# A change to a kernel

A Trainium2 kernel in Tile. Each change is traced through the code before it is run; then its result is given, and at the end why.

## The inputs

From the reference program:

~~~python
D_MODEL = 1024
BATCH = 1
SEQ = 256
DEPTH = 2
GRID_W = 64
HEAD_DIM = 64
POOL_WIDTH = D_MODEL // 4
POOL_WINDOWS = (2, 4, 8, 16)
POOL_GROUP = POOL_WIDTH // len(POOL_WINDOWS)
RWKV_WIDTH = D_MODEL // 4
RWKV_HEADS = RWKV_WIDTH // HEAD_DIM
DECAY_LORA = 32
AAA_LORA = 32
GATE_LORA = 64
GN_EPS = 64e-5
RWKV_IN = 3 * RWKV_WIDTH + 2 * DECAY_LORA + 2 * AAA_LORA + GATE_LORA
ATTN_WIDTH = D_MODEL // 2
ATTN_HEADS = ATTN_WIDTH // HEAD_DIM
ATTN_KV_HEADS = ATTN_HEADS // 4
ATTN_KV_WIDTH = ATTN_KV_HEADS * HEAD_DIM
Q_BLOCK = 128
ROPE_THETA = 10000.0
QK_EPS = 1e-6
IN_WIDTH = POOL_WIDTH + RWKV_IN + ATTN_WIDTH + 2 * ATTN_KV_WIDTH
N_GROUPS = 4
EXPERTS_PER_GROUP = 8
N_EXPERTS = N_GROUPS * EXPERTS_PER_GROUP
TOP_K = 2
EXPERT_HIDDEN = D_MODEL // 2
MOE_BLOCK = 256
DEEPNORM_ALPHA = float((2 * DEPTH) ** 0.25)
DEEPNORM_BETA = float((8 * DEPTH) ** -0.25)
LN_EPS = 1e-5
kernel_name = "hybrid_pool_rwkv7_axialgqa_hiermoe_encoder"
~~~

The reference program's inputs, by name, type and shape:

~~~text
x: float32 [1, 256, 1024]
w_in: float32 [2, 1024, 1984]
mu_prev: float32 [2, 960]
mu_next: float32 [2, 960]
pool_w: float32 [2, 4, 64, 64]
pool_scale: float32 [2, 256]
rw_w0: float32 [2, 2, 256]
rw_w_up: float32 [2, 2, 32, 256]
rw_a0: float32 [2, 2, 256]
rw_a_up: float32 [2, 2, 32, 256]
rw_g_up: float32 [2, 64, 256]
rw_k_k: float32 [2, 256]
rw_k_a: float32 [2, 256]
rw_r_k: float32 [2, 4, 64]
rw_gn_g: float32 [2, 256]
rw_gn_b: float32 [2, 256]
q_norm: float32 [2, 64]
k_norm: float32 [2, 64]
w_o: float32 [2, 1024, 1024]
ln1_g: float32 [2, 1024]
ln1_b: float32 [2, 1024]
router_group: float32 [2, 1024, 4]
router_group_b: float32 [2, 4]
router_expert: float32 [2, 1024, 32]
router_expert_b: float32 [2, 32]
exp_gate: float32 [2, 32, 1024, 512]
exp_up: float32 [2, 32, 1024, 512]
exp_down: float32 [2, 32, 512, 1024]
ln2_g: float32 [2, 1024]
ln2_b: float32 [2, 1024]
~~~

## The kernel

This version passes the check below. Parts that the changes do not touch are left out, as marked.

~~~python
import math
from contextlib import ExitStack
import concourse.bass as bass
import concourse.tile as tile
from concourse import mybir
from concourse._compat import with_exitstack
F32 = mybir.dt.float32
I32 = mybir.dt.int32
U32 = mybir.dt.uint32
AF = mybir.ActivationFunctionType
OP = mybir.AluOpType
AX = mybir.AxisListType
DEPTH = 2
T = 256
D = 1024
HD = 64
NE = 32
CH = 64
ALPHA = float((2 * DEPTH) ** 0.25)
KAPPA = math.exp(-0.5)
LN_EPS = 1e-5
GN_EPS = 64e-5
QK_EPS = 1e-6
NCP = 36
C_UP = NCP
C_GUP = C_UP + 512
C_PW = C_GUP + 256
C_RT = C_PW + 128
C_BR = C_RT + 320
C_LN = C_BR + 40 + 256
C_TOT = C_LN + 32
K_ID, K_BLK, K_TRI, K_AM = 0, 128, 256, 384
K_LN = K_AM + 256
K_L16 = K_LN + 32
K_I32 = K_L16 + 128
K_BM = K_I32 + 32
K_IOTA = K_BM + 2
K_COS = K_IOTA + 64
K_SIN = K_COS + 128
K_RC = K_SIN + 128
K_TOT = K_RC + 512
PLAN = [1, 0, 1, 1, 3, 0, 1, 2, 0, 0, 1, 1, 1, 2, 1, 0, 1, 1, 0, 0, 1, 2, 2, 0, 1, 2, 0, 2, 0, 0, 0, 0, 4, 0, 1, 2, 3, 1, 0, 1, 1, 0, 0, 4, 0, 0, 1, 0, 0, 2, 0, 1, 1, 1, 1, 1, 2, 0, 2, 3]
CUT = 0
RING = 4
RING2 = 3
SETS_SIG = "sigmoid_and_others"
SETS_EXP = "natural_log_exp_and_others"
SETS_SILU = "silu_and_others"
@with_exitstack
def tile_encoder(ctx: ExitStack, tc: tile.TileContext, x_tok, x_t, w_a0, w_a1, w_b0, w_b1, w_o,
                 cols, ln_rows, consts, e_gate, e_up, e_down, out):
    nc = tc.nc
    V, A, G, PE = nc.vector, nc.scalar, nc.gpsimd, nc.tensor
    PSUM = bass.MemoryType.PSUM
    cp = ctx.enter_context(tc.tile_pool(name="const", bufs=1))
    wp = ctx.enter_context(tc.tile_pool(name="ring", bufs=RING))
    xp = ctx.enter_context(tc.tile_pool(name="x", bufs=2))
    ctx.enter_context(tc.manual_schedule())
    def x8(name):
        return xp.tile([128, 2, D], F32, name=name, tag="x8", bufs=2)
    def x8t(name):
        return xp.tile([128, 8, T], F32, name=name, tag="x8", bufs=2)
    def ring(src, n=4096):
        w = wp.tile([128, 4096], F32, name="w", tag="w", bufs=RING)
        nc.sync.dma_start(out=w[:, :n], in_=src)
        return w[:, :n]
    def load_cols(l, eng=None):
        t_ = cp.tile([128, C_TOT], F32, name="ly", tag="ly", bufs=1)
        (eng or nc.sync).dma_start(out=t_, in_=cols[l])
        return t_
# ... lines 71 to 73 left out
    P = load_cols(0, nc.scalar)
    kc = cp.tile([128, K_TOT], F32, name="kc")
    wa1 = ring(w_a1[0])
    nc.scalar.dma_start(out=kc, in_=consts)
    x = x8("x")
    ident = kc[:, K_ID:K_ID + 128]
    blk = kc[:, K_BLK:K_BLK + 128]
    tri = kc[:, K_TRI:K_TRI + 128]
    amask = [kc[:, K_AM + 128 * d:K_AM + 128 * d + 128] for d in range(2)]
    lmask = kc[:, K_LN:K_LN + 32]
    m16 = [kc[:, K_L16 + 64 * d:K_L16 + 64 * d + 64] for d in range(2)]
    eye32 = kc[:, K_I32:K_I32 + 32]
    bsel = kc[:, K_BM:K_BM + 2]
    iota = kc[:, K_IOTA:K_IOTA + 64]
    cosc = kc[:, K_COS:K_COS + 128].rearrange("p (i d) -> p i d", i=2)
    sinc = kc[:, K_SIN:K_SIN + 128].rearrange("p (i d) -> p i d", i=2)
    rcnt = kc[:, K_RC:K_RC + 512].rearrange("p (j t) -> p j t", j=2)
    A.preload_act_table_set(SETS_SIG)
    zero = cp.tile([128, 512], mybir.dt.bfloat16, name="zero")
    G.memset(zero, 0.0)
    eps = cp.tile([128, 6], F32, name="eps")
    for n, v in enumerate((LN_EPS, GN_EPS, QK_EPS, 16.0 * math.log(2.0), -0.5, 1.0)):
        G.memset(eps[:, n:n + 1], v)
    smask = cp.tile([128, 512], F32, name="smask")
    G.memset(smask, 1.0)
    G.memset(smask.rearrange("p (c t) -> p c t", t=64)[:, :, 0:1], 0.0)
    ones = cp.tile([128, 128], F32, name="ones")
    G.memset(ones, 1.0)
    TTf = []
    for d in range(2):
        t_ = cp.tile([128, 8, 64], F32, name=f"TTf{d}")
        G.memset(t_, 0.0)
        TTf.append(t_)
    eye64 = cp.tile([128, 64], F32, name="eye64")
    lnc = cp.tile([128, 376], F32, name="lnc")
    lnc = {"rt": lnc[:, 0:320].rearrange("p (k e) -> p k e", k=8), "br": lnc[:, 320:360],
           "g2": lnc[:, 360:368], "b2": lnc[:, 368:376]}
    def clear(ps):
        PE.matmul(ps, lhsT=zero[:, 0:128], rhs=zero, start=True, stop=False, skip_group_check=True)
    def acc(ps, lhsT, rhs):
        PE.matmul(ps, lhsT=lhsT, rhs=rhs, start=False, stop=True, skip_group_check=True)
    def mm(ps, lhsT, rhs, start=True, stop=True, pos=None):
        if pos is None:
            PE.matmul(ps, lhsT=lhsT, rhs=rhs, start=start, stop=stop)
        else:
            PE.matmul(ps, lhsT=lhsT, rhs=rhs, start=start, stop=stop, tile_position=pos)
    def rsqrt_act(dst, src, bias, scale=1.0):
        A.activation(dst, src, AF.Ln, bias=bias, scale=scale)
        A.activation(dst, dst, AF.Exp, scale=-0.5)
    def half(h2):
        return slice(64 * h2, 64 * h2 + 64)
    def quad(q4):
        return slice(32 * q4, 32 * q4 + 32)
    def ln_core(pool, v, i):
        st = pool.tile([128, 2, 6], F32, name="lnst", tag="lnst", bufs=2)
        for h in range(2):
            V.bn_stats(st[:, h], v[:, i, 512 * h:512 * h + 512])
        mv = pool.tile([128, 5], F32, name="lnmv", tag="lnmv", bufs=2)
        V.bn_aggr(mv[:, 0:2], st)
        V.tensor_scalar(mv[:, 2:3], mv[:, 1:2], LN_EPS, None, op0=OP.add)
        G.tensor_tensor(mv[:, 3:4], mv[:, 2:3], eps[:, 4:5], op=OP.pow)
        V.scalar_tensor_tensor(mv[:, 4:5], mv[:, 0:1], -1.0, mv[:, 3:4], op0=OP.mult, op1=OP.mult)
        A.activation(v[:, i, 512:], v[:, i, 512:], AF.Identity, scale=mv[:, 3:4], bias=mv[:, 4:5])
        V.tensor_scalar(v[:, i, 0:512], v[:, i, 0:512], mv[:, 0:1], mv[:, 3:4], op0=OP.subtract, op1=OP.mult)
    def mixer(mix, pr, P, lnc, x, xT, wA0, wA1, wB0, wB1, wo):
        def s2(shape, name):
            return mix.tile(shape, F32, name=name, tag="r", bufs=16)
        def s4(shape, name):
            return mix.tile(shape, F32, name=name, tag="s4", bufs=6)
        def s1(shape, name):
            return mix.tile(shape, F32, name=name, tag="s1", bufs=6)
        def c2(shape, name):
            return mix.tile(shape, F32, name=name, tag="c2", bufs=6)
        def tiny(shape, name, bufs=1):
            return mix.tile(shape, F32, name=name, tag=name, bufs=bufs)
        def bank(name):
            return pr.tile([128, 512], F32, name=name, tag="r", bufs=5)
        def bankc(name):
            return pr.tile([128, 512], F32, name=name, tag="c", bufs=3)
        def col(n, rows=128):
            return P[0:rows, n:n + 1]
        def proj(bk, w, off, rows=128):
            ps = bk("pj")[0:rows, 0:256]
            for k in range(8):
                mm(ps, w[:, k, off:off + rows], xT[:, k], start=(k == 0), stop=(k == 7))
            return ps
        c0 = tiny([128, 8], "c0")
        kac = tiny([128, 2], "kac")
        def shift(ps, dst, m, rows=128):
            A.activation(dst, ps, AF.Copy, scale=c0[0:rows, m:m + 1])
            V.scalar_tensor_tensor(dst[:, 1:], ps[:, :T - 1], col(m, rows), dst[:, 1:], op0=OP.mult, op1=OP.add)
            V.scalar_tensor_tensor(dst[:, :T - 1], ps[:, 1:], col(8 + m, rows), dst[:, :T - 1],
                                   op0=OP.mult, op1=OP.add)
        ypl = tiny([128, 2, T], "ypl")
        oT = tiny([128, 4, T], "oT")
        def side():
            PW = T + 16
            dts = []
            for j in range(2):
                u = tiny([128, PW], "pu")
                G.memset(u[:, 0:8], 0.0)
                G.memset(u[:, PW - 8:PW], 0.0)
                ps = bankc("pj")[:, 0:256]
                for k in range(8):
                    mm(ps, wB0[:, k, 128 * j:128 * j + 128], xT[:, k], start=(k == 0), stop=(k == 7))
                    if k == 3:
                        yield
                A.copy(u[:, 8:8 + T], ps)
                sa = tiny([128, PW], "psa")
                sbb = tiny([128, PW], "psb")
                G.tensor_tensor(sa[:, 1:PW], u[:, 0:PW - 1], u[:, 1:PW], op=OP.add)
                if j == 0:
                    G.tensor_tensor(sbb[64:128, 8:8 + T], sa[64:128, 7:7 + T], sa[64:128, 9:9 + T], op=OP.add)
                    G.tensor_copy(sbb[0:64, 8:8 + T], sa[0:64, 8:8 + T])
                else:
                    G.tensor_tensor(sbb[:, 2:PW - 1], sa[:, 1:PW - 2], sa[:, 3:PW], op=OP.add)
                    G.tensor_tensor(sa[:, 4:PW - 3], sbb[:, 2:PW - 5], sbb[:, 6:PW - 1], op=OP.add)
                    G.tensor_tensor(sbb[64:128, 8:8 + T], sa[64:128, 4:4 + T], sa[64:128, 12:12 + T], op=OP.add)
                    G.tensor_copy(sbb[0:64, 8:8 + T], sa[0:64, 8:8 + T])
                dt_ = tiny([128, T], "pd", 2)
                G.tensor_tensor(dt_, sbb[:, 8:8 + T], rcnt[:, j], op=OP.mult)
                G.tensor_tensor(dt_, dt_, u[:, 8:8 + T], op=OP.subtract)
                dts.append(dt_)
                yield
            qn_b = P[:, C_BR + 40:C_BR + 40 + 256].rearrange("p (a d) -> p a d", a=4)
            def trig(tab, n, name):
                t_ = tiny([128, 2, 64], name)
                G.tensor_tensor(t_, tab, qn_b[:, n:n + 1].to_broadcast([128, 2, 64]), op=OP.mult)
                return t_
            gck, gsk, gcq, gsq = trig(cosc, 2, "gck"), trig(sinc, 3, "gsk"), trig(cosc, 0, "gcq"), trig(sinc, 1, "gsq")
            def rope(ps, nh, gc, gs, i, name):
                p4 = ps.rearrange("p (h d) -> p h d", h=nh)
                o = c2([128, nh, 64], name)
                t2 = c2([128, nh, 64], name + "t")
                V.tensor_tensor(o, p4, gc[:, i:i + 1].to_broadcast([128, nh, 64]), op=OP.mult)
                for hf in range(2):
                    V.tensor_tensor(t2[:, :, 32 * hf:32 * hf + 32], p4[:, :, 32 - 32 * hf:64 - 32 * hf],
                                    gs[:, i:i + 1, 32 * hf:32 * hf + 32].to_broadcast([128, nh, 32]), op=OP.mult)
                G.tensor_tensor(o, o, t2, op=OP.add)
                return o
            def rms(ps, nh, name):
                sq_ = c2([128, nh, 64], name + "q")
                A.activation(sq_.rearrange("p h d -> p (h d)"), ps, AF.Square)
                ss = tiny([128, nh], name + "s", 2)
                V.tensor_reduce(ss, sq_, axis=AX.X, op=OP.add)
                rsqrt_act(ss, ss, eps[:, 2:3], scale=1.0 / HD)
                return ss
# ... lines 221 to 237 left out
            def q_tr(i):
                pt = bankc("pqt")
                for a in range(4):
                    PE.transpose(pt[:, 128 * a:128 * a + 128], qrs[i][:, 128 * a:128 * a + 128], ident)
                A.copy(qT[:, :, 128 * i:128 * i + 128], pt.rearrange("p (a t) -> p a t", a=4))
            for i in range(2):
# ... lines 244 to 250 left out
                rq.append(r_)
                qrs.append(rope(ps, 8, gcq, gsq, i, "qr").rearrange("p h d -> p (h d)"))
                yield
                if i == 0:
                    pkt = bankc("pkt")
                    for n in range(2):
                        PE.transpose(pkt[:, 128 * n:128 * n + 128], krs[n].rearrange("p h d -> p (h d)"), ident)
                    A.copy(kT, pkt[:, 0:256])
                    yield
            for j in range(2):
                ps = bankc("pl")
                for g in range(2):
                    mm(ps[half(g), 0:T], P[half(g), C_PW + 64 * j:C_PW + 64 * j + 64], dts[j][half(g)])
                A.activation(ypl[:, j], ps[:, 0:T], AF.Copy, scale=col(34 + j))
            yield
            q_tr(0)
            yield
            q_tr(1)
            yield
            rt = P[:, C_RT:C_RT + 320].rearrange("p (k e) -> p k e", k=8)
            rtb = c2([128, 8, 40], "rtb")
            def lcol(m):
                return P[:, C_LN + 8 * m:C_LN + 8 * m + 8].rearrange("p (k e) -> p k e", e=1).to_broadcast([128, 8, 40])
            G.tensor_tensor(lnc["rt"], rt, lcol(0), op=OP.mult)
            G.tensor_tensor(rtb, rt, lcol(1), op=OP.mult)
# ... lines 276 to 296 left out
            def norm_t(pr_, sm):
                V.reciprocal(sm, sm)
                for i in range(2):
                    V.tensor_scalar(pr_[:, i], pr_[:, i], sm[:, i:i + 1], None, op0=OP.mult)
                pt = bankc("ptp").rearrange("p (s t) -> p s t", s=2)
                for s in range(2):
                    for i in range(2):
                        PE.transpose(pt[:, s, 128 * i:128 * i + 128], pr_[:, i, 128 * s:128 * s + 128], ident)
                pT = c2([128, 2, T], "pT")
                A.copy(pT, pt)
                return pT
            def pv(a, pts):
                po = bankc("po")
                for s in range(2):
                    for u in range(2):
                        mm(po[half(u), 0:T], Va[:, s, 64 * u:64 * u + 64], pts[u][:, s], start=(s == 0), stop=(s == 1))
                A.copy(oT[:, a], po[:, 0:T])
            yT = [ypl[:, 0], ypl[:, 1]] + [oT[:, a] for a in range(4)]
            sc, pts = [], []
            au = [(a, u) for a in range(4) for u in range(2)]
            for n in range(len(au) + 2):
                if n < len(au):
                    sc.append(scores(*au[n]))
                    yield
# ... lines 321 to 329 left out
            for i in range(2):
                for h in range(2):
                    ps = bankc("wo")
                    for k in range(6):
                        mm(ps, yT[k][:, 128 * i:128 * i + 128], wo[h][:, k], start=(k == 0), stop=(k == 5))
                        if k in (1, 3):
                            yield
                    o_ = x[:, i, 512 * h:512 * h + 512]
                    V.scalar_tensor_tensor(o_, o_, ALPHA, ps, op0=OP.mult, op1=OP.add)
                    yield
        gen = side()
        plan = iter(PLAN)
        def fill(n=None):
            for _ in range(next(plan, 0) if n is None else n):
                next(gen, None)
        V.tensor_scalar(c0, P[:, 0:8], -1.0, 1.0, op0=OP.mult, op1=OP.add)
        V.tensor_sub(c0, c0, P[:, 8:16])
        V.tensor_scalar(kac, P[:, 26:28], -1.0, 1.0, op0=OP.mult, op1=OP.add)
        wdad = s1([128, T], "wdad")
        shift(proj(bank, wA0, 0), wdad, 0)
        gd = s1([64, T], "gd")
        shift(proj(bank, wA0, 128, 64), gd, 1, 64)
        tw = s1([128, T], "tw")
        A.activation(tw[0:64], wdad[0:64], AF.Tanh)
        A.copy(tw[64:128], wdad[64:128])
        sgd = s1([64, T], "sgd")
        A.activation(sgd, gd, AF.Sigmoid)
        kf = s2([128, 2, T], "kf")
# ... lines 358 to 375 left out
        for j in range(2):
            mm(psg[:, j], P[0:64, C_GUP + 128 * j:C_GUP + 128 * j + 128], sgd)
        sq = s2([128, 512], "sq")
        kkf = kk.rearrange("p j t -> p (j t)")
        A.activation(sq, kkf, AF.Square)
        rf = s2([128, 2, T], "rf")
        vf = s2([128, 2, T], "vf")
        pr_ = [proj(bank, wA1, 128 * j) for j in range(2)]
        gg = s2([128, 2, T], "gg_s")
        A.copy(gg, psg)
        pss = bank("pss")
        mm(pss, blk, sq)
        A.preload_act_table_set(SETS_EXP)
        fill()
        rn = s2([128, 512], "rn")
        ss_ = s2([128, 512], "ss")
        pin, pex, pinv, pall = [], [], [], []
        for d in range(2):
            L = sga[d].rearrange("p j t -> p (j t)")
            if d == 0:
                V.tensor_tensor_scan(L, smask, L, 0.0, op0=OP.mult, op1=OP.add)
                V.tensor_scalar(ss_, pss, 1e-24, None, op0=OP.max)
            else:
                V.tensor_tensor_scan(L[:, ::-1], smask, L[:, ::-1], 0.0, op0=OP.mult, op1=OP.add)
            L3 = L.rearrange("p (c t) -> p c t", t=64)
            Pp = mix.tile([128, 8, 65], F32, name="Pp", tag="Pp", bufs=2)
            o = 1 - d
            G.memset(Pp[:, :, 64 * d:64 * d + 1], 1.0)
            A.activation(Pp[:, :, o:o + 64], L3, AF.Exp, scale=-KAPPA)
            Pi = s2([128, 2, T], "Pi")
            A.activation(Pi.rearrange("p j t -> p (j t)"), L, AF.Exp, scale=KAPPA)
# ... lines 407 to 410 left out
            pa = tiny([128, 8], f"pall{d}")
            G.tensor_copy(pa, Pp[:, :, 64 * (1 - d)])
            pall.append(pa.rearrange("p (j c) -> p j c", j=2))
            pin.append(Pp[:, :, o:o + 64])
            pex.append(Pp[:, :, d:d + 64])
            pinv.append(Pi)
        for j in range(2):
            shift(pr_[j], rf[:, j], 4 + j)
        V.scalar_tensor_tensor(sq, sq, -0.5, ss_, op0=OP.mult, op1=OP.mult)
        V.scalar_tensor_tensor(rn, sq, 1.5, rn, op0=OP.add, op1=OP.mult)
# ... lines 421 to 423 left out
        ZR = [s4([128, 2, 2, T], "zr") for d in range(2)]
        Bt, Kt, khl = [], [], []
        for d in range(2):
            a = sga[2 + d]
            kh = s2([128, 2, T], "kh")
            for j in range(2):
                V.tensor_scalar(kh[:, j], a[:, j], col(26 + j), kac[:, j:j + 1], op0=OP.mult, op1=OP.add)
            V.tensor_tensor(ZR[d][:, 0].rearrange(ch4, t=64), kk.rearrange(ch4, t=64), pex[d], op=OP.mult)
            V.tensor_mul(a, kk, a)
            V.tensor_mul(a, a, pinv[d])
            Bt.append(a)
            G.tensor_tensor(ZR[d][:, 1].rearrange(ch4, t=64), rf.rearrange(ch4, t=64), pin[d], op=OP.mult)
            khl.append(kh)
        for d in range(2):
            G.tensor_tensor(khl[d], khl[d], kf, op=OP.mult)
            kt = s2([128, 2, T], "kt")
            G.tensor_tensor(kt, khl[d], pinv[d], op=OP.mult)
            Kt.append(kt)
        pv_ = [proj(bank, wA1, 256 + 128 * j) for j in range(2)]
        for j in range(2):
            shift(pv_[j], vf[:, j], 6 + j)
        fill()
        khs = khl[0]
        G.tensor_tensor(khs, khs, khl[1], op=OP.add)
        G.tensor_tensor(khs, khs, rf, op=OP.mult)
        for j in range(2):
            G.tensor_scalar(khs[:, j], khs[:, j], col(28 + j), None, op0=OP.mult)
        bon = s2([128, 512], "bon")
        def q_of(q):
            return q // 4, (q // 2) % 2, q % 2
        xc = s2([128, 2, 2, 4, 32], "xc")
        lm = lmask.rearrange("p (q t) -> p q t", q=1).to_broadcast([128, 4, 32])
        for d in range(2):
            for hh in range(2):
                ps = bank("lp")[:, 0:128].rearrange("p (q t) -> p q t", q=4)
                for q in range(4):
                    jh, i = q // 2, q % 2
                    for qd in range(4):
                        t0 = 128 * i + 32 * qd
                        z = ZR[d][half(hh), 0, jh, t0:t0 + 32]
                        b = Bt[d][half(hh), jh, t0:t0 + 32]
                        mm(ps[quad(qd), q], z if d == 0 else b, b if d == 0 else z, pos=(64 * hh, 32 * qd))
                V.tensor_tensor(xc[:, d, hh], ps, lm, op=OP.mult)
                fill()
        lo = s2([128, 16, 2, 16], "lo")
        V.transpose(lo.rearrange("p s b r -> p s (b r)"),
                    xc.rearrange("p d h q (b s) -> p s b (d h q)", b=2))
        Tl, nMp = tiny([128, 272], "Tl"), tiny([128, 272], "nMp")
        def rc(t_):
            return t_[:, 0:256].rearrange("p (r c) -> p c r", c=16)
        V.tensor_tensor(rc(nMp), lo[:, :, 0], lo[:, :, 1], op=OP.add)
        V.tensor_tensor(rc(Tl), lo[:, :, 0], lo[:, :, 1], op=OP.add)
        V.memset(Tl.rearrange("p (a b) -> p a b", b=17)[:, :, 0:1], 1.0)
        def blkv(t_, m, lo_r, lo_c):
            n = 8 // m
            v_ = t_.rearrange("p (n e) -> p n e", n=n)[:, :, 16 * lo_r:16 * (lo_r + m)]
            return v_.rearrange("p n (r c) -> p n r c", c=16)[:, :, :, lo_c:lo_c + m]
        def lane_steps():
            for m in (2, 4, 8):
                n = 8 // m
                X = tiny([128, 64], "lx")[:, 0:n * m * m].rearrange("p (n i j) -> p n i j", n=n, i=m)
# ... lines 485 to 502 left out
        def chunk_prod(src, d, hh, at):
            ps = bank("ap").rearrange("p (q t) -> p q t", q=4)
            for q in range(4):
                jh, i = q // 2, q % 2
                for par in range(2):
                    t0 = 128 * i + 64 * par
                    mm(ps[half(par), q].rearrange("p (a t) -> p a t", a=2), src[half(hh), jh, t0:t0 + 64],
                       ZR[d][half(hh), :, jh, t0:t0 + 64])
            V.tensor_tensor(at[:, hh].rearrange("p q a t -> p q (a t)"), ps, mb[d], op=OP.mult)
        def to_tok(view, name):
            ps = bank("tk").rearrange("p (i n) -> p i n", i=2)
            for j in range(2):
                for i in range(2):
                    PE.transpose(ps[:, i, 128 * j:128 * j + 128], view(j, i), ident)
            o = s2([128, 2, 256], name)
            A.copy(o, ps)
            return o
        fill()
        for d in range(2):
            at = s4([128, 2, 4, 2, 64], "ATb")
            for hh in range(2):
                next(lanes, None)
                chunk_prod(Bt[d], d, hh, at)
                fill()
            ATb[d] = at.rearrange("p h q a t -> p (h q) a t")
        Vn = to_tok(lambda j, i: vf[:, j, 128 * i:128 * i + 128], "Vn")
        fill()
        psb = bank("psb")
        mm(psb, blk, khs.rearrange("p j t -> p (j t)"))
        next(lanes, None)
        Zn, Bn, Kn = [], [], []
        for d in range(2):
            Zn.append(to_tok(lambda j, i: ZR[d][:, 0, j, 128 * i:128 * i + 128], "Zn"))
            fill()
            Bn.append(to_tok(lambda j, i: Bt[d][:, j, 128 * i:128 * i + 128], "Bn"))
            fill()
        next(lanes, None)
        Tp = s2([128, 16, 2, 16], "Tp")
        for b in range(2):
            V.tensor_scalar(Tp[:, :, b], rc(Tl), bsel[:, b:b + 1], None, op0=OP.mult)
        TA = s2([128, 16, 2, 16], "TA")
        TB = s2([128, 16, 2, 16], "TB")
        V.transpose(TA.rearrange("p q b c -> p c b q"), Tp.rearrange("p c b r -> p c (b r)"))
        V.transpose(TB.rearrange("p q b c -> p c b q"), Tp.rearrange("p c b r -> p r b c"))
        TA = TA.rearrange("p q b c -> p q (b c)")
        TB = TB.rearrange("p q b c -> p q (b c)")
        TNc = [TA[:, 0:8], TB[:, 8:16]]
        TTc = [TB[:, 0:8], TA[:, 8:16]]
        V.tensor_mul(bon, psb, vf.rearrange("p j t -> p (j t)"))
        def nat(tile_, q, par):
            hh, jh, i = q_of(q)
            return tile_[half(par), i, 128 * jh + 64 * hh:128 * jh + 64 * hh + 64]
        def bank8(name):
            return bank(name).rearrange("p (q t) -> p q t", q=8)
        def b8(ap, n=64):
            return ap.rearrange("p (q t) -> p q t", q=1).to_broadcast([128, 8, n])
        AT16 = []
        for d in range(2):
            t_ = s2([128, 8, 64], "AT16")
            G.tensor_tensor(t_, ATb[d][:, :, 0], b8(m16[d]), op=OP.mult)
            AT16.append(t_)
        for d in range(2):
            at = s4([128, 2, 4, 2, 64], "ATk")
            for hh in range(2):
                chunk_prod(Kt[d], d, hh, at)
                fill()
            ATk[d] = at.rearrange("p h q a t -> p (h q) a t")
            Kn.append(to_tok(lambda j, i: Kt[d][:, j, 128 * i:128 * i + 128], "Kn"))
            fill()
        def bank32(name):
            return bank(name)[:, 0:256].rearrange("p (q t) -> p q t", q=8)
        def each32(ps, lhs, rhs):
            for q in range(8):
                for qd in range(4):
                    mm(ps[quad(qd), q], lhs(q, qd), rhs(q, qd), pos=(32 * qd, 32 * qd))
        Xk, IX, TN, X1 = [], [], [], []
        for d in range(2):
            ps = bank32("i1")
            each32(ps, lambda q, qd: AT16[d][quad(qd), q, 32 * (qd % 2):32 * (qd % 2) + 32],
                   lambda q, qd: TNc[d][quad(qd), q])
            t_ = s1([128, 8, 32], "IX")
            V.tensor_tensor(t_, b8(eye32, 32), ps, op=OP.subtract)
            IX.append(t_)
            fill()
        for d in range(2):
            psn = bank32("i2")
            each32(psn, lambda q, qd: TTc[d][quad(qd), q], lambda q, qd: IX[d][quad(qd), q])
            t_ = s1([128, 8, 32], "TN")
            V.tensor_copy(t_, psn)
            TN.append(t_)
            fill()
        for d in range(2):
            pst = bank32("i3")
# ... lines 596 to 612 left out
        for d in range(2):
            ps = bank8("xk")
            for q in range(8):
                for par in range(2):
                    mm(ps[half(par), q], ATk[d][half(par), q, 0], nat(Vn, q, par))
            xk = s2([128, 8, 64], "Xk")
            A.copy(xk, ps)
            Xk.append(xk)
            fill()
        for d in range(2):
            ps = bank32("i5")
            for q in range(8):
                for par in range(2):
                    sq_, tq_ = 2 * par + d, 2 * par + 1 - d
                    mm(ps[quad(sq_), q], X1[d][quad(tq_), q], TTf[d][quad(tq_), q, 32 * (1 - d):32 * (1 - d) + 32],
                       pos=(32 * tq_, 32 * sq_))
            for par in range(2):
                sq_ = 2 * par + d
                A.activation(TTf[d][quad(sq_), :, 32 * (1 - d):32 * (1 - d) + 32], ps[quad(sq_)], AF.Copy, scale=-1.0)
            fill()
        Gn, W2, HT, St = [], [], [], []
        for d in range(2):
            ps = bank8("gn")
            for q in range(8):
                for par in range(2):
                    mm(ps[half(par), q], TTf[d][half(par), q], nat(Zn[d], q, par))
            gn = s2([128, 8, 64], "Gn")
            A.copy(gn, ps)
            Gn.append(gn)
            fill()
        for d in range(2):
            ps = bank8("w2")
            for q in range(8):
                for par in range(2):
                    mm(ps[half(par), q], TTf[d][half(par), q], Xk[d][half(par), q])
            w2 = s2([128, 8, 64], "W2")
            A.activation(w2, ps, AF.Copy, scale=-1.0)
            W2.append(w2)
            fill()
        order = [[0, 1, 2, 3], [3, 2, 1, 0]]
        IN, PJ = [], []
        for d in range(2):
            HT.append(s2([128, 2, 4, 64], "HT"))
            IN.append(s1([128, 2, 2, 64], "IN"))
            PJ.append(s2([128, 2, 4, 64], "PJ"))
        for d in range(2):
            for par in range(2):
                nn = 1 if par else 2
                cs = [2 * i + par for i in range(2) if 2 * i + par != order[d][0]]
                p1 = bank("nh").rearrange("p (j c t) -> p j c t", j=2, t=64)
                for c in cs:
                    for jh in range(2):
                        for hh in range(2):
                            q = 4 * hh + 2 * jh + c // 2
                            mm(p1[half(hh), jh, c // 2], Gn[d][half(par), q], ATb[d][half(par), q, 1])
                            if c == nn:
                                mm(p1[half(hh), jh, 2], Gn[d][half(par), q], nat(Bn[d], q, par))
                for c in cs:
                    V.tensor_tensor(HT[d][:, :, c], ZR[d][:, 1, :, 64 * c:64 * c + 64], p1[:, :, c // 2],
                                    op=OP.subtract)
                V.tensor_tensor(IN[d][:, :, par],
                                eye64.rearrange("p (j t) -> p j t", j=1).to_broadcast([128, 2, 64]),
                                p1[:, :, 2], op=OP.subtract)
                fill()
        for d in range(2):
            for par in range(2):
# ... lines 679 to 681 left out
                for c in js:
                    for jh in range(2):
                        for hh in range(2):
                            q = 4 * hh + 2 * jh + c // 2
                            acc(p2[half(hh), jh, c // 2], nat(Kn[d], q, par), nat(Vn, q, par))
                            acc(p2[half(hh), jh, c // 2], nat(Bn[d], q, par), W2[d][half(par), q])
                for c in js:
# ... lines 689 to 692 left out
        def chain(s):
            for d in range(2):
                c = order[d][s]
                ps = bank("st").rearrange("p (j t) -> p j t", t=64)
                for jh in range(2):
                    for hh in range(2):
                        mm(ps[half(hh), jh], IN[d][half(hh), jh, c % 2], St[d][c][half(hh), jh])
                sn = tiny([128, 2, 64], "Sn", 4)
                for jh in range(2):
                    V.scalar_tensor_tensor(sn[:, jh], ps[:, jh], pall[d][:, jh, c:c + 1], PJ[d][:, jh, c],
                                           op0=OP.mult, op1=OP.add)
                St[d][order[d][s + 1]] = sn
        wkv = s2([128, 2, 4, 64], "wkv")
        def local_out(par):
            p1 = bank("ya").rearrange("p (j i t) -> p j i t", j=2, t=64)
            clear(p1.rearrange("p j c t -> p (j c t)"))
            for d in range(2):
                for jh in range(2):
                    for i in range(2):
                        for hh in range(2):
                            q = 4 * hh + 2 * jh + i
                            acc(p1[half(hh), jh, i], nat(Vn, q, par), ATk[d][half(par), q, 1])
                            acc(p1[half(hh), jh, i], W2[d][half(par), q], ATb[d][half(par), q, 1])
            A.copy(wkv.rearrange("p j (i r) t -> p j i r t", r=2)[:, :, :, par], p1[:, :, 0:2])
# ... lines 717 to 762 left out
    def experts(mo, pm, l, lnc, xh):
        def s2(shape, name, bufs=1):
            return mo.tile(shape, F32, name=name, tag=name, bufs=bufs)
        def tiny(shape, name, dt=F32, bufs=1):
            return mo.tile(shape, dt, name=name, tag=name, bufs=bufs)
        def bank(name, tag="a"):
            return pm.tile([128, 512], F32, name=name, tag=tag, bufs=2)
        nload = [0]
        def load(src):
            n = nload[0] % (RING + RING2)
            nload[0] += 1
            if RING - 2 <= n < RING - 2 + RING2:
                w = mo.tile([128, 4096], F32, name="w2", tag="w2", bufs=RING2)
                nc.sync.dma_start(out=w, in_=src)
                return w
            return ring(src)
        NPAIR = NE // 2
        def load_pair(p):
            g = [load(e_gate[l, 2 * p + a]).rearrange("p (k n) -> p k n", k=8) for a in range(2)]
            u = [load(e_up[l, 2 * p + a]).rearrange("p (k n) -> p k n", k=8) for a in range(2)]
            dn = [load(e_down[l, 2 * p + a]).rearrange("p (k n) -> p k n", k=4) for a in range(2)]
            return g, u, dn
        def load_ln(n):
            gb = []
            for m in range(2):
                b = s2([128, D], "lnb", 2)
                nc.sync.dma_start(out=b[0:1], in_=ln_rows[l, n + m:n + m + 1, :])
                gb.append(b)
            return gb
        def spread_ln(gb):
            for b in gb:
                G.partition_broadcast(b, b[0:1])
# ... lines 795 to 797 left out
        slot = tiny([128, 2, NE], "slot")
# ... lines 799 to 891 left out
            def bc(ap):
                return ap.rearrange("p i (a s) -> p i a s", s=1).to_broadcast([128, 2, 2, 64])
# ... lines 894 to 910 left out
        def gate_up(xg, wg, wu):
            ps_g, ps_u = bank("pg", "gu"), bank("pu", "gu")
            for ps, w in ((ps_g, wg), (ps_u, wu)):
                for k in range(8):
                    wk_ = [w(a, k) for a in range(2)]
                    for a in range(2):
                        mm(ps[half(a)], xg[:, k, 64 * a:64 * a + 64], wk_[a], start=(k == 0), stop=(k == 7))
            h_ = s2([128, 512], "h")
            A.activation(h_, ps_g, AF.Silu)
            V.tensor_mul(h_, h_, ps_u)
            return h_
# ... lines 922 to 937 left out
        def combine(oht, y):
            for i in range(2):
                for hf in range(2):
                    ps = bank("pc", "c")
                    mm(ps, oht[:, 128 * i:128 * i + 128], y[:, 512 * hf:512 * hf + 512])
                    o_ = xr[:, i, 512 * hf:512 * hf + 512]
                    V.tensor_add(o_, o_, ps)
        def pair_sl(p):
            return slot[:, :, 2 * p:2 * p + 2], gate[:, :, 2 * p:2 * p + 2]
# ... lines 947 to 957 left out
                        def wt(src, a, lo, ncol=512):
                            t_ = s2([128, D], "lnb", 2)[:, 0:ncol]
                            v_ = src[l].rearrange("(q a) p n -> a q p n", a=2)[a]
                            v_ = v_[bass.ds(pi, 1)].rearrange("o p n -> (o p) n")
                            nc.sync.dma_start(out=t_, in_=v_[:, lo:lo + ncol])
                            return t_
# ... lines 964 to 1036 left out
    def mixer_weights(l, a0, a1):
        w = [a0, a1, ring(w_b0[l]), ring(w_b1[l])]
        w = [t_.rearrange("p (k n) -> p k n", k=8) for t_ in w]
        return w + [[ring(w_o[l, h]).rearrange("p (k n) -> p k n", k=8) for h in range(2)]]
# ... lines 1041 to 1044 left out
    for l in range(DEPTH):
        with tc.tile_pool(name=f"mix{l}", bufs=1) as mix, tc.tile_pool(name=f"pr{l}", bufs=1, space=PSUM) as pr:
# ... lines 1047 to 1049 left out
        with tc.tile_pool(name=f"moe{l}", bufs=1) as mo, tc.tile_pool(name=f"pm{l}", bufs=1, space=PSUM) as pm:
# ... lines 1051 to 1055 left out
def _consts():
    import numpy as np
    f = np.float32
    k = np.zeros((128, K_TOT), f)
    p = np.arange(128)
    s = p % 64
    k[:, K_ID:K_ID + 128] = np.eye(128)
    k[:, K_BLK:K_BLK + 128] = (p[:, None] // 64) == (p[None] // 64)
    k[:, K_TRI:K_TRI + 128] = p[:, None] < p[None]
    t = np.arange(64)
    for d in range(2):
        gt = (t[None] > s[:, None]) if d == 0 else (t[None] < s[:, None])
        ge = (t[None] >= s[:, None]) if d == 0 else (t[None] <= s[:, None])
        k[:, K_AM + 128 * d:K_AM + 128 * d + 64] = gt
        k[:, K_AM + 128 * d + 64:K_AM + 128 * d + 128] = ge
        same = (s[:, None] // 32) == (t[None] // 32)
        hs, ht = (s[:, None] // 16) % 2, (t[None] // 16) % 2
        k[:, K_L16 + 64 * d:K_L16 + 64 * d + 64] = same & (hs == d) & (ht == 1 - d)
    a, b = (p % 32)[:, None], np.arange(32)[None]
    k[:, K_LN:K_LN + 32] = -((a > b) & (a // 16 == b // 16)).astype(f)
    k[:, K_I32:K_I32 + 32] = a == b
    k[:, K_BM] = (p // 16) % 2 == 0
    k[:, K_BM + 1] = (p // 16) % 2 == 1
    k[:, K_IOTA:K_IOTA + 64] = np.arange(1, 65)
    tok = np.arange(T)
    half = HD // 2
    inv = (f(10000.0) ** (-np.arange(0, half, 2, dtype=f) / f(half))).astype(f)
    ar = (tok // 64).astype(f)[:, None] * inv
    ac = (tok % 64).astype(f)[:, None] * inv
    ang = np.concatenate([ar, ac, ar, ac], -1).astype(f)
    cos, sin = np.cos(ang).astype(f), np.sin(ang).astype(f)
    sin[:, 0:32] *= -1
    k[:, K_COS:K_COS + 128] = cos.reshape(2, 128, 64).transpose(1, 0, 2).reshape(128, 128)
    k[:, K_SIN:K_SIN + 128] = sin.reshape(2, 128, 64).transpose(1, 0, 2).reshape(128, 128)
    rc = np.zeros((256, T), f)
    for g, w in enumerate((2, 4, 8, 16)):
        lo, hi = np.clip(tok - w // 2, 0, T), np.clip(tok + w - w // 2, 0, T)
        rc[64 * g:64 * g + 64] = f(1.0) / (hi - lo).astype(f)
    k[:, K_RC:K_RC + 512] = rc.reshape(2, 128, T).transpose(1, 0, 2).reshape(128, 512)
    return k
def _layout(inp):
    import numpy as np
    f = np.float32
    g = {n: np.asarray(v) for n, v in inp.items()}
    L = DEPTH
    hp = np.r_[0:16, 32:48, 16:32, 48:64]
# ... lines 1102 to 1106 left out
    at = 256 + 960
# ... lines 1108 to 1110 left out
    def win(c):
        return np.ascontiguousarray(g["w_in"][:, :, c].reshape(L, 128, 8 * len(c)))
# ... lines 1113 to 1128 left out
    def two(o, a):
        c[:, :, o:o + 2] = a.reshape(L, 2, 128).transpose(0, 2, 1)
# ... lines 1131 to 1142 left out
    c[:, 0:64, C_GUP:C_GUP + 256] = g["rw_g_up"]
    c[:, :, C_PW:C_PW + 128] = g["pool_w"].reshape(L, 2, 128, 64).transpose(0, 2, 1, 3).reshape(L, 128, 128)
    rt = np.concatenate([g["router_group"], np.zeros((L, D, 4), f), g["router_expert"]], -1)
    c[:, :, C_RT:C_RT + 320] = rt.reshape(L, 128, 320)
    br = np.concatenate([g["router_group_b"], np.full((L, 4), -1e30, f), g["router_expert_b"], g["q_norm"][:, hp],
                         g["q_norm"][:, hr], g["k_norm"][:, hp], g["k_norm"][:, hr]], -1)
    c[:, :, C_BR:C_BR + 296] = br[:, None]
    for m, name in enumerate(("ln1_g", "ln1_b", "ln2_g", "ln2_b")):
        c[:, :, C_LN + 8 * m:C_LN + 8 * m + 8] = g[name].reshape(L, 128, 8)
    d["cols"] = c
    d["ln_rows"] = np.ascontiguousarray(np.stack([g["ln1_g"], g["ln1_b"], g["ln2_g"], g["ln2_b"]], 1))
    d["consts"] = _consts()
    d["e_gate"] = g["exp_gate"].reshape(L, NE, 128, 4096)
    d["e_up"] = g["exp_up"].reshape(L, NE, 128, 4096)
    d["e_down"] = g["exp_down"].reshape(L, NE, 128, 4096)
    return d
def kernel(**inputs):
    import numpy as np
    import concourse.bacc as _bacc
    from concourse.bass_utils import run_bass_kernel_spmd as _run
    nc = _bacc.Bacc("TRN2", target_bir_lowering=False, num_devices=1)
    arrays, args = {}, []
    for name, a in _layout(inputs).items():
        arrays[f"in_{name}_dram"] = a
        args.append(nc.dram_tensor(f"in_{name}_dram", a.shape, F32, kind="ExternalInput").ap())
    o = nc.dram_tensor("out_0_dram", (1, T, D), F32, kind="ExternalOutput").ap()
# ... lines 1169 to 1174 left out
~~~

## The check

Each version is built for the chip and then run in the instruction-level simulator with its race detector on. The run must end, and the outputs must be finite and agree with the reference within bounds. A version can fail by a data race, a semaphore race, a deadlock, NaN or inf, wrong values, a read of memory that it has not written, or a refusal by the build. The simulator fills memory that was never written with NaN and refuses most reads of bytes that still belong to an earlier tile. Tile gives a tile its slot at its first write; tiles of one tag take their slots in the order in which the code first writes them, while other ready work may be reordered; a deadlock over slots is found when the kernel is built.

## Change 1, to the kernel above

~~~diff
--- before.py
+++ after.py
@@ -37,18 +37,17 @@
 K_IOTA = K_BM + 2
 K_COS = K_IOTA + 64
 K_SIN = K_COS + 128
-K_RC = K_SIN + 128
-K_TOT = K_RC + 512
+K_TOT = K_SIN + 128
 PLAN = [1, 0, 1, 1, 3, 0, 1, 2, 0, 0, 1, 1, 1, 2, 1, 0, 1, 1, 0, 0, 1, 2, 2, 0, 1, 2, 0, 2, 0, 0, 0, 0, 4, 0, 1, 2, 3, 1, 0, 1, 1, 0, 0, 4, 0, 0, 1, 0, 0, 2, 0, 1, 1, 1, 1, 1, 2, 0, 2, 3]
 CUT = 0
-RING = 4
+RING = 6
 RING2 = 3
 SETS_SIG = "sigmoid_and_others"
 SETS_EXP = "natural_log_exp_and_others"
 SETS_SILU = "silu_and_others"
 @with_exitstack
 def tile_encoder(ctx: ExitStack, tc: tile.TileContext, x_tok, x_t, w_a0, w_a1, w_b0, w_b1, w_o,
-                 cols, ln_rows, consts, e_gate, e_up, e_down, out):
+                 cols, ln_rows, consts, rcnt, e_gate, e_up, e_down, out):
     nc = tc.nc
     V, A, G, PE = nc.vector, nc.scalar, nc.gpsimd, nc.tensor
     PSUM = bass.MemoryType.PSUM
@@ -87,29 +86,22 @@
     iota = kc[:, K_IOTA:K_IOTA + 64]
     cosc = kc[:, K_COS:K_COS + 128].rearrange("p (i d) -> p i d", i=2)
     sinc = kc[:, K_SIN:K_SIN + 128].rearrange("p (i d) -> p i d", i=2)
-    rcnt = kc[:, K_RC:K_RC + 512].rearrange("p (j t) -> p j t", j=2)
     A.preload_act_table_set(SETS_SIG)
-    zero = cp.tile([128, 512], mybir.dt.bfloat16, name="zero")
+    zero = cp.tile([128, 128], mybir.dt.bfloat16, name="zero")
     G.memset(zero, 0.0)
     eps = cp.tile([128, 6], F32, name="eps")
     for n, v in enumerate((LN_EPS, GN_EPS, QK_EPS, 16.0 * math.log(2.0), -0.5, 1.0)):
         G.memset(eps[:, n:n + 1], v)
-    smask = cp.tile([128, 512], F32, name="smask")
-    G.memset(smask, 1.0)
-    G.memset(smask.rearrange("p (c t) -> p c t", t=64)[:, :, 0:1], 0.0)
     ones = cp.tile([128, 128], F32, name="ones")
     G.memset(ones, 1.0)
-    TTf = []
-    for d in range(2):
-        t_ = cp.tile([128, 8, 64], F32, name=f"TTf{d}")
-        G.memset(t_, 0.0)
-        TTf.append(t_)
     eye64 = cp.tile([128, 64], F32, name="eye64")
     lnc = cp.tile([128, 376], F32, name="lnc")
     lnc = {"rt": lnc[:, 0:320].rearrange("p (k e) -> p k e", k=8), "br": lnc[:, 320:360],
            "g2": lnc[:, 360:368], "b2": lnc[:, 368:376]}
     def clear(ps):
-        PE.matmul(ps, lhsT=zero[:, 0:128], rhs=zero, start=True, stop=False, skip_group_check=True)
+        PE.matmul(ps.rearrange("p (a t) -> p a t", a=4), lhsT=zero,
+                  rhs=zero.rearrange("p (a t) -> p a t", a=1).to_broadcast([128, 4, 128]),
+                  start=True, stop=False, skip_group_check=True)
     def acc(ps, lhsT, rhs):
         PE.matmul(ps, lhsT=lhsT, rhs=rhs, start=False, stop=True, skip_group_check=True)
     def mm(ps, lhsT, rhs, start=True, stop=True, pos=None):
@@ -137,11 +129,11 @@
         V.tensor_scalar(v[:, i, 0:512], v[:, i, 0:512], mv[:, 0:1], mv[:, 3:4], op0=OP.subtract, op1=OP.mult)
     def mixer(mix, pr, P, lnc, x, xT, wA0, wA1, wB0, wB1, wo):
         def s2(shape, name):
-            return mix.tile(shape, F32, name=name, tag="r", bufs=16)
+            return mix.tile(shape, F32, name=name, tag="r", bufs=11)
         def s4(shape, name):
             return mix.tile(shape, F32, name=name, tag="s4", bufs=6)
         def s1(shape, name):
-            return mix.tile(shape, F32, name=name, tag="s1", bufs=6)
+            return mix.tile(shape, F32, name=name, tag="s1", bufs=3)
         def c2(shape, name):
             return mix.tile(shape, F32, name=name, tag="c2", bufs=6)
         def tiny(shape, name, bufs=1):
@@ -157,6 +149,10 @@
             for k in range(8):
                 mm(ps, w[:, k, off:off + rows], xT[:, k], start=(k == 0), stop=(k == 7))
             return ps
+        for tag, n, bufs in (("Pp", 520, 2), ("gck", 128, 1), ("gsk", 128, 1), ("gcq", 128, 1), ("gsq", 128, 1),
+                             ("Tl", 272, 1), ("nMp", 272, 1), ("lx", 64, 1), ("lprod", 512, 1), ("c2", 512, 6),
+                             ("kT", 256, 1), ("Va", 256, 1), ("s1", 256, 3), ("s4", 1024, 6)):
+            mix.tile([128, n], F32, name=tag, tag=tag, bufs=bufs)
         c0 = tiny([128, 8], "c0")
         kac = tiny([128, 2], "kac")
         def shift(ps, dst, m, rows=128):
@@ -165,12 +161,12 @@
             V.scalar_tensor_tensor(dst[:, :T - 1], ps[:, 1:], col(8 + m, rows), dst[:, :T - 1],
                                    op0=OP.mult, op1=OP.add)
         ypl = tiny([128, 2, T], "ypl")
-        oT = tiny([128, 4, T], "oT")
         def side():
             PW = T + 16
-            dts = []
+            rcn = c2([128, 2, T], "rcn")
+            nc.scalar.dma_start(out=rcn, in_=rcnt)
             for j in range(2):
-                u = tiny([128, PW], "pu")
+                u = c2([128, PW], "pu")
                 G.memset(u[:, 0:8], 0.0)
                 G.memset(u[:, PW - 8:PW], 0.0)
                 ps = bankc("pj")[:, 0:256]
@@ -179,8 +175,8 @@
                     if k == 3:
                         yield
                 A.copy(u[:, 8:8 + T], ps)
-                sa = tiny([128, PW], "psa")
-                sbb = tiny([128, PW], "psb")
+                sa = c2([128, PW], "psa")
+                sbb = c2([128, PW], "psb")
                 G.tensor_tensor(sa[:, 1:PW], u[:, 0:PW - 1], u[:, 1:PW], op=OP.add)
                 if j == 0:
                     G.tensor_tensor(sbb[64:128, 8:8 + T], sa[64:128, 7:7 + T], sa[64:128, 9:9 + T], op=OP.add)
@@ -190,10 +186,9 @@
                     G.tensor_tensor(sa[:, 4:PW - 3], sbb[:, 2:PW - 5], sbb[:, 6:PW - 1], op=OP.add)
                     G.tensor_tensor(sbb[64:128, 8:8 + T], sa[64:128, 4:4 + T], sa[64:128, 12:12 + T], op=OP.add)
                     G.tensor_copy(sbb[0:64, 8:8 + T], sa[0:64, 8:8 + T])
-                dt_ = tiny([128, T], "pd", 2)
-                G.tensor_tensor(dt_, sbb[:, 8:8 + T], rcnt[:, j], op=OP.mult)
+                dt_ = ypl[:, j]
+                G.tensor_tensor(dt_, sbb[:, 8:8 + T], rcn[:, j], op=OP.mult)
                 G.tensor_tensor(dt_, dt_, u[:, 8:8 + T], op=OP.subtract)
-                dts.append(dt_)
                 yield
             qn_b = P[:, C_BR + 40:C_BR + 40 + 256].rearrange("p (a d) -> p a d", a=4)
             def trig(tab, n, name):
@@ -260,7 +255,7 @@
             for j in range(2):
                 ps = bankc("pl")
                 for g in range(2):
-                    mm(ps[half(g), 0:T], P[half(g), C_PW + 64 * j:C_PW + 64 * j + 64], dts[j][half(g)])
+                    mm(ps[half(g), 0:T], P[half(g), C_PW + 64 * j:C_PW + 64 * j + 64], ypl[half(g), j])
                 A.activation(ypl[:, j], ps[:, 0:T], AF.Copy, scale=col(34 + j))
             yield
             q_tr(0)
@@ -310,8 +305,8 @@
                 for s in range(2):
                     for u in range(2):
                         mm(po[half(u), 0:T], Va[:, s, 64 * u:64 * u + 64], pts[u][:, s], start=(s == 0), stop=(s == 1))
-                A.copy(oT[:, a], po[:, 0:T])
-            yT = [ypl[:, 0], ypl[:, 1]] + [oT[:, a] for a in range(4)]
+                A.copy(qT[:, a], po[:, 0:T])
+            yT = [ypl[:, 0], ypl[:, 1]] + [qT[:, a] for a in range(4)]
             sc, pts = [], []
             au = [(a, u) for a in range(4) for u in range(2)]
             for n in range(len(au) + 2):
@@ -342,6 +337,9 @@
         def fill(n=None):
             for _ in range(next(plan, 0) if n is None else n):
                 next(gen, None)
+        smask = s2([128, 512], "smask")
+        G.memset(smask, 1.0)
+        G.memset(smask.rearrange("p (c t) -> p c t", t=64)[:, :, 0:1], 0.0)
         V.tensor_scalar(c0, P[:, 0:8], -1.0, 1.0, op0=OP.mult, op1=OP.add)
         V.tensor_sub(c0, c0, P[:, 8:16])
         V.tensor_scalar(kac, P[:, 26:28], -1.0, 1.0, op0=OP.mult, op1=OP.add)
@@ -379,7 +377,6 @@
         kkf = kk.rearrange("p j t -> p (j t)")
         A.activation(sq, kkf, AF.Square)
         rf = s2([128, 2, T], "rf")
-        vf = s2([128, 2, T], "vf")
         pr_ = [proj(bank, wA1, 128 * j) for j in range(2)]
         gg = s2([128, 2, T], "gg_s")
         A.copy(gg, psg)
@@ -392,12 +389,12 @@
         pin, pex, pinv, pall = [], [], [], []
         for d in range(2):
             L = sga[d].rearrange("p j t -> p (j t)")
+            L3 = L.rearrange("p (c t) -> p c t", t=64)
             if d == 0:
                 V.tensor_tensor_scan(L, smask, L, 0.0, op0=OP.mult, op1=OP.add)
                 V.tensor_scalar(ss_, pss, 1e-24, None, op0=OP.max)
             else:
                 V.tensor_tensor_scan(L[:, ::-1], smask, L[:, ::-1], 0.0, op0=OP.mult, op1=OP.add)
-            L3 = L.rearrange("p (c t) -> p c t", t=64)
             Pp = mix.tile([128, 8, 65], F32, name="Pp", tag="Pp", bufs=2)
             o = 1 - d
             G.memset(Pp[:, :, 64 * d:64 * d + 1], 1.0)
@@ -436,10 +433,10 @@
             khl.append(kh)
         for d in range(2):
             G.tensor_tensor(khl[d], khl[d], kf, op=OP.mult)
-            kt = s2([128, 2, T], "kt")
-            G.tensor_tensor(kt, khl[d], pinv[d], op=OP.mult)
-            Kt.append(kt)
+            G.tensor_tensor(pinv[d], khl[d], pinv[d], op=OP.mult)
+            Kt.append(pinv[d])
         pv_ = [proj(bank, wA1, 256 + 128 * j) for j in range(2)]
+        vf = s2([128, 2, T], "vf")
         for j in range(2):
             shift(pv_[j], vf[:, j], 6 + j)
         fill()
@@ -448,7 +445,6 @@
         G.tensor_tensor(khs, khs, rf, op=OP.mult)
         for j in range(2):
             G.tensor_scalar(khs[:, j], khs[:, j], col(28 + j), None, op0=OP.mult)
-        bon = s2([128, 512], "bon")
         def q_of(q):
             return q // 4, (q // 2) % 2, q % 2
         xc = s2([128, 2, 2, 4, 32], "xc")
@@ -532,8 +528,6 @@
         next(lanes, None)
         Zn, Bn, Kn = [], [], []
         for d in range(2):
-            Zn.append(to_tok(lambda j, i: ZR[d][:, 0, j, 128 * i:128 * i + 128], "Zn"))
-            fill()
             Bn.append(to_tok(lambda j, i: Bt[d][:, j, 128 * i:128 * i + 128], "Bn"))
             fill()
         next(lanes, None)
@@ -548,6 +542,7 @@
         TB = TB.rearrange("p q b c -> p q (b c)")
         TNc = [TA[:, 0:8], TB[:, 8:16]]
         TTc = [TB[:, 0:8], TA[:, 8:16]]
+        bon = s2([128, 512], "bon")
         V.tensor_mul(bon, psb, vf.rearrange("p j t -> p (j t)"))
         def nat(tile_, q, par):
             hh, jh, i = q_of(q)
@@ -576,6 +571,9 @@
                 for qd in range(4):
                     mm(ps[quad(qd), q], lhs(q, qd), rhs(q, qd), pos=(32 * qd, 32 * qd))
         Xk, IX, TN, X1 = [], [], [], []
+        late = x8("late").rearrange("p i (h q t) -> p i h q t", h=2, t=64)
+        TTf = [late[:, 0, d] for d in range(2)]
+        G.memset(late[:, 0], 0.0)
         for d in range(2):
             ps = bank32("i1")
             each32(ps, lambda q, qd: AT16[d][quad(qd), q, 32 * (qd % 2):32 * (qd % 2) + 32],
@@ -630,13 +628,16 @@
                 sq_ = 2 * par + d
                 A.activation(TTf[d][quad(sq_), :, 32 * (1 - d):32 * (1 - d) + 32], ps[quad(sq_)], AF.Copy, scale=-1.0)
             fill()
+        for d in range(2):
+            Zn.append(to_tok(lambda j, i: ZR[d][:, 0, j, 128 * i:128 * i + 128], "Zn"))
+            fill()
         Gn, W2, HT, St = [], [], [], []
         for d in range(2):
             ps = bank8("gn")
             for q in range(8):
                 for par in range(2):
                     mm(ps[half(par), q], TTf[d][half(par), q], nat(Zn[d], q, par))
-            gn = s2([128, 8, 64], "Gn")
+            gn = late[:, 1, d]
             A.copy(gn, ps)
             Gn.append(gn)
             fill()
@@ -652,9 +653,9 @@
         order = [[0, 1, 2, 3], [3, 2, 1, 0]]
         IN, PJ = [], []
         for d in range(2):
-            HT.append(s2([128, 2, 4, 64], "HT"))
+            HT.append(ZR[d][:, 1].rearrange("p j (c t) -> p j c t", t=64))
             IN.append(s1([128, 2, 2, 64], "IN"))
-            PJ.append(s2([128, 2, 4, 64], "PJ"))
+            PJ.append(late[:, 1, d].rearrange("p (j c) t -> p j c t", j=2))
         for d in range(2):
             for par in range(2):
                 nn = 1 if par else 2
@@ -668,7 +669,7 @@
                             if c == nn:
                                 mm(p1[half(hh), jh, 2], Gn[d][half(par), q], nat(Bn[d], q, par))
                 for c in cs:
-                    V.tensor_tensor(HT[d][:, :, c], ZR[d][:, 1, :, 64 * c:64 * c + 64], p1[:, :, c // 2],
+                    V.tensor_tensor(HT[d][:, :, c], HT[d][:, :, c], p1[:, :, c // 2],
                                     op=OP.subtract)
                 V.tensor_tensor(IN[d][:, :, par],
                                 eye64.rearrange("p (j t) -> p j t", j=1).to_broadcast([128, 2, 64]),
@@ -1091,8 +1092,7 @@
     for g, w in enumerate((2, 4, 8, 16)):
         lo, hi = np.clip(tok - w // 2, 0, T), np.clip(tok + w - w // 2, 0, T)
         rc[64 * g:64 * g + 64] = f(1.0) / (hi - lo).astype(f)
-    k[:, K_RC:K_RC + 512] = rc.reshape(2, 128, T).transpose(1, 0, 2).reshape(128, 512)
-    return k
+    return k, np.ascontiguousarray(rc.reshape(2, 128, T).transpose(1, 0, 2))
 def _layout(inp):
     import numpy as np
     f = np.float32
@@ -1151,7 +1151,7 @@
         c[:, :, C_LN + 8 * m:C_LN + 8 * m + 8] = g[name].reshape(L, 128, 8)
     d["cols"] = c
     d["ln_rows"] = np.ascontiguousarray(np.stack([g["ln1_g"], g["ln1_b"], g["ln2_g"], g["ln2_b"]], 1))
-    d["consts"] = _consts()
+    d["consts"], d["rcnt"] = _consts()
     d["e_gate"] = g["exp_gate"].reshape(L, NE, 128, 4096)
     d["e_up"] = g["exp_up"].reshape(L, NE, 128, 4096)
     d["e_down"] = g["exp_down"].reshape(L, NE, 128, 4096)
~~~

### Trace

1. Hunks in order.
 - Constants: K_RC leaves `kc`, `RING` goes from 4 to 6, and a DRAM argument `rcnt` is added.
 - Const pool: `zero` shrinks to 128 columns; `smask` and `TTf` leave; `clear` broadcasts its rhs.
 - Mixer tags: "r" 16→11, "s1" 6→3; a loop of unwritten `mix.tile` calls is added.
 - side(): `rcn`, `pu`, `psa`, `psb` go to "c2"; `pd` becomes `ypl[:, j]`; `oT` becomes `qT`.
 - Mixer body: `smask` in "r"; `vf`, `bon`, `Zn` are created later; Kt overwrites `pinv`; `late` (tag x8) holds TTf, Gn and PJ; HT overwrites `ZR[d][:, 1]`.
 - Host: `_consts` returns two arrays.

2. Names and shapes. The tuple assignment evaluates once and inserts "consts", then "rcnt", before "e_gate". This matches the signature `consts, rcnt, e_gate`. `rc.reshape(2, 128, T).transpose(1, 0, 2)` is (128, 2, 256), and `rcn` is [128, 2, 256]. The bytes match the old K_RC columns. How kernel() passes the list is partly left out, but `args` is appended in layout order.

3. `clear`. The output is 512 fp32 seen as 4×128, and the rhs is 128 columns repeated four times by step 0. That makes 512 output columns in one 2 KiB bank, with bf16 operands. The Trainium skill's PSUM page says `first_mm` clears the whole bank across the written quadrants. All 128 lhsT columns are active, so the clearing is the same as before.

4. Pool branch on "c2", 6 slots. First writes run rcn, u0, sa0, sbb0, u1, sa1, sbb1. Does the seventh need rcn's slot, which is still read by the j=1 multiply? Slots come from a free pool rather than a fixed rotation, and u0, sa0 and sbb0 are finished after `G.tensor_tensor(dt_, dt_, u[:, 8:8 + T]...)` at j=0. No cycle follows. Bytes: u has columns 0:8, 8:264 and 264:272 all written; sa starts at column 1 and is read from 1; sbb is read over 8:264, all written.

5. `ypl[:, j]` as difference, then result. Both g matmuls read `ypl[half(g), j]` into `ps`, and only then does A overwrite it from `ps`. The activation depends on those matmuls. Closed.

6. `qT` as output. Does `pv(a)` overwrite queries still needed? `scores` is left out; the pair list is (a, u) with u inner, and `pts` holds both u before `pv(a)`. Its result goes to `qT[:, a]`, while later scores belong to higher a. The pv matmuls depend on both probability tiles of a, so they follow its scores.

7. Tag "r", 11 slots; a slot is taken at first write.
 - Before Pi0: smask, kf, kk, four sga, sq, gg, ss make 10. `rf` is first written after the loop. Pi0 is the 11th; sga[0] then ends. rn is the next; smask ends after the second scan, so Pi1 is the 11th.
 - Then sga[1] ends and rf is the 11th. sq, ss and rn end by the kk normalisation.
 - kh0, kh1: kf, kk, sga2, sga3, gg, Pi0, Pi1, rf and two give 10. With Kt in place and vf late, the count falls.

8. The tightest point comes after AT16: gg, Kt0, Kt1, Vn, Bn0, Bn1, TA, TB, bon, AT16 twice = 11. Kn0 would be the twelfth. `to_tok` first transposes Kt[0] into a bank, its last read, since both chunk_prod calls precede it; the A.copy then takes that slot. Kn1 is the same with Kt[1]. Later: gg, Vn, two Bn, two Kn, bon = 7, plus Xk 2 and Zn 2 = 11. Both Zn end in the "gn" loop before W2, so W2 fits. This assumes the left-out X1 is not in "r" at the peak.

9. Kt over `pinv`. `V.tensor_mul(a, a, pinv[d])` reads pinv in the previous loop; `G.tensor_tensor(pinv[d], khl[d], pinv[d])` is elementwise in place on the same bytes. Tile orders V's read before G's write.

10. "s1", 3 slots. wdad, gd, tw, sgd: sgd waits for wdad, whose last read is `A.copy(tw[64:128], wdad[64:128])`, earlier on A. Then IX0, IX1, TN0, TN1: TN1 waits for IX0 to end. If the left-out "i3" reads IX, V waits at TN1 for PE's i3 of d=0, which needs IX0 rather than TN1, provided it reads only d=0 operands. The question is whether side work from the fill after TN1 puts a V-dependent PE instruction in between. Visible fills place that call at number 24 (1+1+4+1+4+1+2+6+2+2), and PLAN's 24th entry is 0; hidden fills may shift this. A possible cycle, not shown.

11. `late` in tag x8 with two slots: x and xT hold both, so the memset waits for xT's last read. Those are the projections for v in the main line (earlier) and in side(). Fills printed before the memset number 20, and PLAN's first 20 entries sum to 17. side() spends 4 yields on the pool, 1 on pkt, 2 after the q blocks, plus left-out ones in the k/v and q loops. Seventeen resumes appear to cover the q projections of i=1. The memset then waits only for earlier PE work; x itself is untouched.

12. h=2, t=64 give q=8, so TTf[d] is [128, 8, 64], zeroed each layer before gn reads off-diagonal blocks. Gn fills `late[:, 1, d]`; the nh loop reads Gn for both d and both par before the PJ loop reuses the bytes.

13. chunk_prod for Bt and Kt has already read it, and each c in `cs` is subtracted in place once, since par splits the c. Zn reads `ZR[d][:, 0]`, a different half. "s4" still holds two each of ZR, ATb, ATk = 6.

14. Space, mix phase. Added: 32768. Saved: 2048 + 768 + 2048 + 4096 + 10240 + 3072 + 4096 + 3264 + 2048 = 31680. Net growth is 1088 bytes; the base total cannot be formed. In the expert phase growth is nearer 24 KiB over an unknown base. The added `mix.tile` loop writes nothing, so it holds no slot. `load` now cycles over 9 with n = 4..6 in "w2", matching 6 + 3 slots.

15. Weighing. No certain fault was found. The reuse points close by data dependence, and slot counts fit exactly at 11. The remaining risks are a slot deadlock at TN1 or `late`, then a space refusal in the expert phase. The riskiest new access is the memset of `late`; the early side projections counted against PLAN close it. The forecast is a pass.

Verdict before the run: it passes the check (chance of passing: 71 in 100).

### Result

The version passed the check.

## Why change 1 passed

A near version deadlocked:

~~~text
DeadlockException: Deadlock detected!
Tile ss_240 (needed by I-242, InstTensorScalarPtr from kernel.py::391) is waiting for a slot of tag 'r' of pool 'mix0' (bufs=9); all of that tag's slots are held by gg_s_224, kf_148, kk_173, sga0_170, sga1_185, sga2_191, sga3_197, smask_111, sq_203.
Tile w_1691 (needed by I-1692, InstDMACopy from kernel.py::64) is waiting for a slot of tag 'w' (without tag= or offset=, a tile's tag is its name) of pool 'ring' (bufs=5); all of that tag's slots are held by w_100, w_1689, w_94, w_96, w_98.
If the tiles on a line above must be live at the same time, raise bufs= for their tag or give some of them another tag.
[cut]
~~~

From that version to this one:

~~~diff
--- before.py
+++ after.py
@@ -41,5 +41,5 @@
 PLAN = [1, 0, 1, 1, 3, 0, 1, 2, 0, 0, 1, 1, 1, 2, 1, 0, 1, 1, 0, 0, 1, 2, 2, 0, 1, 2, 0, 2, 0, 0, 0, 0, 4, 0, 1, 2, 3, 1, 0, 1, 1, 0, 0, 4, 0, 0, 1, 0, 0, 2, 0, 1, 1, 1, 1, 1, 2, 0, 2, 3]
 CUT = 0
-RING = 5
+RING = 6
 RING2 = 3
 SETS_SIG = "sigmoid_and_others"
@@ -130,5 +130,5 @@
     def mixer(mix, pr, P, lnc, x, xT, wA0, wA1, wB0, wB1, wo):
         def s2(shape, name):
-            return mix.tile(shape, F32, name=name, tag="r", bufs=9)
+            return mix.tile(shape, F32, name=name, tag="r", bufs=11)
         def s4(shape, name):
             return mix.tile(shape, F32, name=name, tag="s4", bufs=6)
@@ -150,4 +150,8 @@
                 mm(ps, w[:, k, off:off + rows], xT[:, k], start=(k == 0), stop=(k == 7))
             return ps
+        for tag, n, bufs in (("Pp", 520, 2), ("gck", 128, 1), ("gsk", 128, 1), ("gcq", 128, 1), ("gsq", 128, 1),
+                             ("Tl", 272, 1), ("nMp", 272, 1), ("lx", 64, 1), ("lprod", 512, 1), ("c2", 512, 6),
+                             ("kT", 256, 1), ("Va", 256, 1), ("s1", 256, 3), ("s4", 1024, 6)):
+            mix.tile([128, n], F32, name=tag, tag=tag, bufs=bufs)
         c0 = tiny([128, 8], "c0")
         kac = tiny([128, 2], "kac")
~~~

The tightest place is tag "r" of pool `mix`, now 11 slots. By the first write of `ss_`, nine tiles are live: smask, kf, kk, four sga, sq and gg. The near version's message lists these nine, with `bufs=9`, and `ss_` waiting.

None of them can end first. smask waits for the d=1 scan, which follows the write of `ss_` on the same engine, whose written order `tc.manual_schedule()` keeps. sga0 is still read by the `Exp` that writes `Pi`, itself a later "r" tile. sq waits for the product with `ss_`; the other tiles have later readers too.

With `tag="r", bufs=11`, `ss_` is the tenth tile and the first `Pi` the eleventh. Then sga0, smask and sga1 end in turn and admit rn, the second `Pi` and rf, if the left-out lines 407 to 410 first write rn at d=0.

The deciding rule comes from the message, the stated check and the code's `tc.manual_schedule()`: when all of its tag's slots are held, a tile waits until a tile of its tag ends, tiles of one tag are first written in code order, and each engine here keeps its written order.

The message's ring line is likely a consequence. The kernel with `RING = 4` passes, and w_94 to w_100, spaced by two, fit the consecutive loads of `mixer_weights`, whose side readers would be stalled. Raising only the ring, or only "r", is not run. The third difference, the loop of `mix.tile` calls, writes nothing, so by the stated rule it takes no slot. The original kernel had 16 slots there and kept smask in the const pool.

On a chip. No chip run of this version is shown, and a pass in the simulator leaves that open.

The trace in hindsight. Step 7 decided it: its ten tiles, "smask, kf, kk, four sga, sq, gg, ss", are the near message's nine holders plus the waiting tile. One detail was false: step 4 says "sbb is read over 8:264", but at j=1 `sbb[:, 2:PW - 5]` and `sbb[:, 6:PW - 1]` read columns 2 to 270. Those columns are all written by `sbb[:, 2:PW - 1]`, so its conclusion stands. The recounts agree: 11 at AT16, 20 printed fills with 17 resumes, 1088 bytes of growth in the mix phase. Steps 6, 7, 8, 10 and 11 rested on left-out lines (`scores`, rn's first write, X1's tag, "i3", the left-out yields). The pass settles their slot and space doubts for this build: no cycle at TN1 or `late`, and no refusal in the expert phase.

To carry over. When a tag loses slots and also gains a tile moved in from another pool, list the tiles live at each first write in code order, and where they hold all of the tag's slots, check that one can end without needing this tile or a later tile of that tag, by data or, under `tc.manual_schedule()`, by the written order of its engine.
